# A change to a kernel

A Trainium2 kernel in raw Bass. Each change is traced through the code before it is run; then its result is given, and at the end why.

## The inputs

From the reference program:

~~~python
D_MODEL = 1024
BATCH = 1
SEQ = 512
DEPTH = 1
N_MIXERS = 2
N_HYENA_LAYERS = (DEPTH + N_MIXERS - 1) // N_MIXERS
N_NA_LAYERS = DEPTH // N_MIXERS
GRID_W = 64
RMS_EPS = 1e-6
HY_SHORT_CONV = 3
HY_EMB_DIM = 33
HY_N_BANDS = (HY_EMB_DIM - 1) // 2
HY_FILTER_WIDTH = 64
HY_FAST_DECAY_PCT = 0.3
HY_SLOW_DECAY_PCT = 1.5
HY_DECAY_TARGET = 1e-2
NA_HEADS = 16
NA_HEAD_DIM = D_MODEL // NA_HEADS
NA_KH = 8
NA_KW = 16
FFN_HIDDEN = -(-8 * D_MODEL // (3 * 256)) * 256
DEPTH_2 = 2
CHUNK = 64
N_MEM = 256
A_GROUPS = 4
A_GROUP_DIM = 128
A_WIDTH = A_GROUPS * A_GROUP_DIM
A_BLOCK = 128
FOX_HEADS = 8
FOX_HEAD_DIM = 64
FOX_WIDTH = FOX_HEADS * FOX_HEAD_DIM
Q_BLOCK = 128
POOL_WINDOWS = (2, 4, 8, 16)
POOL_GROUP_DIM = 128
POOL_WIDTH = len(POOL_WINDOWS) * POOL_GROUP_DIM
CONV_WIDTH = 512
CONV_K = 3
MIX_WIDTH = 1024
EVEN_IN = 2 * A_WIDTH + 3 * FOX_WIDTH + FOX_HEADS
ODD_IN = POOL_WIDTH + 3 * CONV_WIDTH
XA_HEADS = 4
XA_HEAD_DIM = 128
XA_WIDTH = XA_HEADS * XA_HEAD_DIM
def setup_inputs(seed=0):
    out = dict(first_inputs(seed))
    for name, value in second_inputs(seed + 1).items():
        if name != "x":
            out[name + "_2"] = value
    return out
def setup_inputs(seed=0):
    import zlib
    import numpy as np
    out = dict(_drawn_inputs(seed))
    spreads = {}
    factors = {'norm_ffn': 2.74,
     'hy_f_b1': 8.0,
     'hy_f_b2': 8.0,
     'hy_f_b3': 8.0,
     'hy_f_freq': 8.0,
     'g_xa_2': 8.0,
     'g_mem_2': 5.503,
     'xa_gq_2': 8.0,
     'xa_gk_2': 8.0,
     'e_g_qn_2': 6.017,
     'e_g_kn_2': 5.236,
     'o_s_pool_2': 2.932}
    for name, (base, spread) in spreads.items():
        noise = np.random.default_rng([zlib.crc32(name.encode()), seed]).standard_normal(out[name].shape)
        drawn = base * np.exp(spread * noise) if base else spread * noise
        out[name] = __import__('jax').numpy.asarray(drawn.astype(out[name].dtype))
    for name, factor in factors.items():
        out[name] = (out[name] * factor).astype(out[name].dtype)
    return out
~~~

## The kernel

This version passes the check below. Parts that the changes do not touch are left out, as marked.

~~~python
import math
from contextlib import ExitStack, contextmanager
import numpy as np
import concourse.bass as bass
from concourse import mybir
P = 128
T = 512
D = 1024
KT = D // P
TT = T // P
FF = -(-(8 * D) // (3 * 256)) * 256
FT = FF // P
# ... lines 13 to 25 left out
HALF = D // 2
# ... lines 27 to 101 left out
    def __init__(self, sem, step=1):
        self.sem, self.step, self.n, self.i, self.per = sem, step, 0, None, 0
# ... lines 104 to 106 left out
    def next(self, k=1):
        self.n += k
        return self.value()
@contextmanager
def counted_loop(eng, trips, counts):
# ... lines 112 to 116 left out
    for c, per in counts.items():
        assert c.n - start[c] == per, (c.sem, c.n - start[c], per)
        c.i, c.n = None, c.n + per * (trips - 1)
def build(nc, ins, out):
# ... lines 121 to 139 left out
    small = at("small", [P, 136])
# ... lines 141 to 187 left out
    s_hi = put("s_hi", [P, TT, HALF], F32R)
    s_lo = put("s_lo", [P, TT, HALF], F32R)
# ... lines 190 to 194 left out
    odd_part = late_h("odd_part", [P, 2, HALF])
    prod = late_h("prod", [P, 2, HALF])
    g_pm = at("g_pm", [P, 2, 2, 2, HALF], offset=tmp_at)
# ... lines 198 to 210 left out
    s_hi = [s_hi, at("s_hi1", [P, TT, HALF], F32R, offset=x_at)]
    s_lo = [s_lo, at("s_lo1", [P, TT, HALF], F32R, offset=x_at + 4 * TT * HALF)]
    x_again = at("x_again", [P, TT, D], offset=zpad_at)
    y_hi, y_lo, y_raw = [], [], []
    e_hi, e_lo, o_hi, o_lo = [[first, at(f"{name}1", [P, TT, HALF], F32R, offset=a_at + 4 * TT * HALF * i)]
                              for i, (name, first) in enumerate((("e_hi", e_hi), ("e_lo", e_lo), ("o_hi", o_hi), ("o_lo", o_lo)))]
    for half, start in enumerate((eo_at, a_at)):
# ... lines 218 to 243 left out
    assert pos[0] <= region + MIXED_AT
# ... lines 245 to 262 left out
    def turned(pt, p, qt, j=None):
        t, qs = pt[qt // 2][p % len(pt[qt // 2])], slice(qt % 2 * P, (qt % 2 + 1) * P)
# ... lines 265 to 280 left out
    assert pos[0] <= region + MIXED_AT
# ... lines 282 to 302 left out
    aux = ctx.enter_context(nc.psum_tensor("aux", [P, 4, 512], F32))
    def sem(name):
        return ctx.enter_context(nc.semaphore(name))
# ... lines 306 to 311 left out
    acc_free = sem("acc_free")
    aux_ready = sem("aux_ready")
    aux_free = sem("aux_free")
    act_input = sem("act_input")
    act_result = sem("act_result")
    act_step = sem("act_step")
    sine_ready = sem("sine_ready")
    z_ready, eo_formed, g_summed = sem("z_ready"), sem("eo_formed"), sem("g_summed")
    c_hi_ready, c_lo_ready = sem("c_hi_ready"), sem("c_lo_ready")
    late_eo_ready = sem("late_eo_ready")
    tap_sum = sem("tap_sum")
# ... lines 323 to 329 stand in the diff
    dve_step = sem("dve_step")
    out_done = sem("out_done")
    in_x = [sem(f"in_x{j}") for j in range(4)]
    in_ident, in_const, in_filter = sem("in_ident"), sem("in_const"), sem("in_filter")
    in_gain, in_param = sem("in_gain"), sem("in_param")
    in_half = [sem(f"in_half{h}") for h in range(2)]
# ... lines 336 to 342 left out
    assert DOWN[-1][1] == FT
# ... lines 344 to 347 left out
    mark, acc_mark = {}, {}
# ... lines 349 to 366 left out
    def half_inputs(eng, half):
        ch = slice(half * HALF, (half + 1) * HALF)
# ... lines 369 to 375 left out
    def _(pe):
        lo_seen, acc_freed, aux_freed = Count(w_lo_ready), Count(acc_free), Count(aux_free)
        inputs, squares, scaled = Count(pe_input), Count(sq_ready), Count(probs_scaled)
        n_acc, n_aux, scores = [0], [0], [0]
# ... lines 380 to 383 left out
        def open_acc(name=None):
            acc_mark[name] = n_acc[0]
            if n_acc[0] >= 4:
                pe.wait_ge(acc_free, acc_freed.next())
            n_acc[0] += 1
            return acc[:, (n_acc[0] - 1) % 4, :]
        def open_aux(name=None):
            if n_aux[0] >= 4:
                pe.wait_ge(aux_free, aux_freed.next())
            mark[name] = n_aux[0]
            n_aux[0] += 1
            return aux[:, (n_aux[0] - 1) % 4, :]
        def aux_result(name):
            pe.wait_ge(aux_free, mark[name] + 1)
# ... lines 398 to 409 left out
        def acc_result(name):
            pe.wait_ge(acc_free, acc_mark[name] + 1)
        def wide_block(r_hi, r_lo, kt=KT, outs=2, between=None, wait_from=KT, n=T, rows=P, name=None,
                       inside=None, each=None, low_from=KT):
# ... lines 414 to 434 left out
        def token_blocks(l_hi, l_lo, tiles, name=None, between=None, inside=None):
            banks = []
            for b in range(2):
                wh, wl = block_in(4, 512)
                for t in range(tiles):
# ... lines 440 to 443 left out
                    for k in range(4):
                        if t == 0 and k == 2:
                            second_half()
                        ts = slice(t * P, (t + 1) * P)
# ... lines 448 to 456 left out
        def stats(sums=sumsq, wait=True):
            if wait:
                pe.wait_ge(acc_free, n_acc[0] - 2)
            bank = open_aux("stats")
            nc.tensor.matmul(bank, ones[:, :], sums[:, :], start=True, stop=True).then_inc(aux_ready, 1)
        def stats_columns(*sums):
# ... lines 463 to 467 left out
            last.then_inc(aux_ready, 1)
        def transposes(name, parts, in_acc=False):
            bank = open_acc(name) if in_acc else open_aux(name)
            for j, part in enumerate(parts):
                n = part.shape[0]
                last = nc.tensor.transpose(bank[:, j * P:j * P + n], part, ident[0:n, 0:n])
            last.then_inc(acc_ready if in_acc else aux_ready, 1)
        def plain(name, l, r, rows=P, n=T):
            bank = open_aux(name)
            nc.tensor.matmul(bank[0:rows, 0:n], l, r, start=True, stop=True).then_inc(aux_ready, 1)
# ... lines 478 to 506 left out
        def taps(half, n):
# ... lines 508 to 511 left out
            for r in range(2):
# ... lines 513 to 516 left out
                nc.tensor.matmul(bank, h3[:, n * P:(n + 1) * P], f_wout[:, r, :], start=True, stop=True)\
                    .then_inc(aux_ready, 3 if last_taps and r else 1)
# ... lines 519 to 530 left out
        def signal(half, in_acc):
            for t in range(TT):
                par, j = t // 2, t % 2
                transposes(("s", half, t), [s_t[:, 4 * half + ct, 256 * j:256 * (j + 1)]
                                            .rearrange("c (n two) -> c two n", two=2)[:, par, :] for ct in range(4)],
                           in_acc=in_acc)
        def tap_norms():
            pe.wait_ge(tap_sum, 2 * TT)
# ... lines 539 to 544 stand in the diff
                                            start=True, stop=True)
            last.then_inc(aux_ready, 4)
        def forward(what, half, f, in_acc, middle=None):
            for par in range(2):
                if par and middle:
                    middle()
                for trig in range(2):
                    name = (what, half, f, 2 * par + trig)
                    if what == "G":
                        r_hi, r_lo = [tile[half] for tile in ((e_hi, e_lo), (o_hi, o_lo))[trig]]
                    else:
                        r_hi, r_lo = s_hi[half], s_lo[half]
                    bank = open_acc(name) if in_acc else open_aux(name)
                    cs = slice(256 * trig + P * f, 256 * trig + P * (f + 1))
                    for n in (2 * par, 2 * par + 1):
                        last = exact(bank, fwd_hi[:, n, cs], fwd_lo[:, n, cs], r_hi[:, n, :], r_lo[:, n, :],
                                     n == 2 * par, n == 2 * par + 1)
                    last.then_inc(acc_ready if in_acc else aux_ready, 1)
# ... lines 563 to 569 stand in the diff
                        ns = slice(256 * odd, 256 * (odd + 1))
                        for t in (j, 2 + j):
                            last = exact(banks[ct][:, ns], y_hi[half][:, 4 * odd + t, cs], y_lo[half][:, 4 * odd + t, cs],
                                         inv_hi[:, t, ns], inv_lo[:, t, ns], t == 0 and not odd, t == 3 and odd == 1)
                    if j == 1:
                        last.then_inc(acc_ready if in_acc else aux_ready, 1)
        pe.wait_ge(acc_free, 12)
        signal(0, False)
        fwd_hi, fwd_lo = block_in(TT, 512, whole=True)
        pe.wait_ge(eo_ready, 2 * TT)
        forward("G", 0, 0, True)
        tap_norms()
        aux_result(("s", 0, TT - 1))
        pe.wait_ge(acc_free, 24)
        forward("S", 0, 0, False, middle=lambda: signal(1, True))
        forward("G", 0, 1, True)
        forward("S", 0, 1, True)
        pe.wait_ge(eo_ready, 3 * TT)
        pe.wait_ge(late_eo_ready, TT)
        forward("G", 1, 0, False)
        acc_result(("s", 1, TT - 1))
        forward("S", 1, 0, False)
        forward("G", 1, 1, True)
# ... lines 593 to 603 left out
        def out_transposes(k, first):
            pe.wait_ge(acc_free, first + k + 1)
            transposes(("out", k), [x[:, k, t * P:(t + 1) * P] for t in range(TT)])
        def swiglu(last=False):
            wide_block(a_hi, a_lo, inside=stats, wait_from=0)
# ... lines 609 to 615 left out
            for pair in range(4):
                banks = []
                for k0, k1 in DOWN:
                    wh, wl = block_in(k1 - k0, 256)
                    for o in range(2):
                        if k0 == 0:
                            banks.append(open_acc())
                        cs = slice(o * P, (o + 1) * P)
# ... lines 624 to 644 left out
        def even_sums():
            pe.wait_ge(acc_free, n_acc[0] - 2)
            stats_columns(sumsq, tmp[4])
        def even_roots():
            operand()
            for first in (40, 44):
# ... lines 651 to 654 left out
                last.then_inc(aux_ready, 1)
        def gmlp(g):
# ... lines 657 to 660 left out
            last.then_inc(aux_ready, 1)
# ... lines 662 to 666 left out
        wide_block(a_hi, a_lo, inside=even_sums, wait_from=0)
# ... lines 668 to 670 left out
        token_blocks(a_hi, a_lo, TT, name="g")
# ... lines 672 to 678 left out
        token_blocks(a_hi, a_lo, TT, name="q", inside=gmlps)
# ... lines 680 to 683 left out
        token_blocks(a_hi, a_lo, TT, name="k", between=lambda: head_transposes("q", q_raw))
        token_blocks(a_hi, a_lo, TT, name="v", between=lambda: head_transposes("k", k_raw))
# ... lines 686 to 688 left out
        def mixed_values(p):
# ... lines 690 to 703 left out
            last.then_inc(aux_ready, 1)
# ... lines 705 to 733 left out
        banks = [open_acc(("mixed", o)) for o in range(2)]
# ... lines 735 to 752 left out
        def cross(layer):
# ... lines 754 to 757 left out
            def query_columns(first):
# ... lines 759 to 768 left out
                last.then_inc(aux_ready, 1 if first == 0 else 3)
# ... lines 770 to 784 left out
            def mix(h):
# ... lines 786 to 793 left out
                last.then_inc(aux_ready, 1)
# ... lines 795 to 852 left out
        wide_block(a_hi, a_lo, inside=stats, wait_from=0)
# ... lines 854 to 869 left out
    def _(dve):
        V = nc.vector
        acc_done, acc_read = Count(acc_ready), Count(acc_free)
        aux_done, aux_read = Count(aux_ready), Count(aux_free)
        to_act, from_act, to_pe, steps = Count(act_input), Count(act_result), Count(pe_input), Count(dve_step)
        n_acc, n_aux = [0], [0]
        inverted = Count(sums_inverted)
        taps_summed = Count(tap_sum)
        newest = [steps]
        def settle():
            if newest[0].n:
                dve.wait_ge(newest[0].sem, newest[0].value())
# ... lines 882 to 885 left out
        def step(ins):
            signal_with(ins, steps)
            settle()
        def for_act(ins):
            signal_with(ins, to_act)
        def for_pe(ins):
            signal_with(ins, to_pe)
        def acted(k=1):
            dve.wait_ge(act_result, from_act.next(k))
# ... lines 895 to 899 left out
        def free_acc(ins, again=False):
# ... lines 901 to 903 left out
        def take_aux():
            settle()
            dve.wait_ge(aux_ready, aux_done.next())
            n_aux[0] += 1
            return aux[:, (n_aux[0] - 1) % 4, :]
        def free_aux(ins, again=False):
# ... lines 910 to 955 left out
        def normed_sum(add, next_gain, after_second=None):
            late = []
            for k in range(KT):
                bank = take_acc()
                for_act(add(k, bank))
                settle()
# ... lines 962 to 971 left out
        for k in range(KT):
            bank, gain = take_aux(), par("norm_mix", k)
            acted()
            for_pe(V.scalar_tensor_tensor(a_lo[:, k, :], bank, gain, a_hi[:, k, :].bitcast(F32), ALU.mult, ALU.subtract))
            add_square(k, sumsq, tmp[k % 2], last=free_aux)
        free_aux(V.tensor_copy(param[:, :], take_aux()[:, 0:NCOL]), again=True)
        def layer_argument(j):
# ... lines 979 to 983 left out
            for part in TWO_PI:
                step(V.scalar_tensor_tensor(h, kbuf[:, :], -part, h, ALU.mult, ALU.add))
# ... lines 986 to 1001 left out
        def convolved(part, ct, e, bank):
            z, row = zbuf[e], part * KT + ct
            acted()
            step(V.scalar_tensor_tensor(bank, z[:, 1:T + 1], par("hy_conv_w", 24 + row), bank, ALU.mult, ALU.add))
            dst = (x0[:, ct, :], s_t[:, ct, :], bank)[part]
            ins = V.scalar_tensor_tensor(dst, z[:, 2:T + 2], par("hy_conv_w", 48 + row), bank, ALU.mult, ALU.add)
            if part == 2:
# ... lines 1009 to 1011 left out
        def taps(half, n):
            acted()
# ... lines 1014 to 1018 left out
            if half:
                dve.wait_ge(eo_ready, 2 * (n + 1))
            spare = 2 if (half, n) == (1, TT - 1) else 0
            aux_done.next(spare)
            aux_read.next(2 + spare)
            n_aux[0] += spare
            V.tensor_tensor(eo[:, 0, n, :], tap0[:, :], banks[1], ALU.add)
            signal_with(V.tensor_tensor(eo[:, 1, n, :], tap0[:, :], banks[1], ALU.subtract), pairs_formed)
        stats()
        for b in range(12):
            j, part = b // 3, b % 3
            bank = normed_z(part * KT + 2 * j, 0)
# ... lines 1031 to 1034 left out
            convolved(part, 2 * j, 0, bank)
            bank = normed_z(part * KT + 2 * j + 1, 1)
            convolved(part, 2 * j + 1, 1, bank)
        def take_four(in_acc):
            settle()
            done, count = (acc_done, n_acc) if in_acc else (aux_done, n_aux)
            dve.wait_ge(done.sem, done.next(4))
            assert count[0] % 4 == 0
            count[0] += 4
            return acc if in_acc else aux
        def free_four(ins, in_acc):
            freed = acc_read if in_acc else aux_read
# ... lines 1047 to 1057 stand in the diff
            V.tensor_tensor(g_pm[:, f, 1, :, :], banks[:, 0:2, :], odd_part[:, :, :], ALU.subtract)
            free_four(V.tensor_tensor(g_pm[:, f, 0, :, :], banks[:, 0:2, :], odd_part[:, :, :], ALU.add), in_acc)
        def both(bank):
            return bank.to_broadcast([P, 2, HALF])
        def signal_sums(in_acc, last=for_act):
            banks = take_four(in_acc)
            acted()
            step(V.tensor_tensor(banks[:, 2:4, :], banks[:, 0:2, :], odd_part[:, :, :], ALU.subtract))
            last(V.tensor_tensor(banks[:, 0:2, :], banks[:, 0:2, :], odd_part[:, :, :], ALU.add))
            settle()
        def sums_elsewhere(in_acc):
            done, freed, count = (acc_done, acc_read, n_acc) if in_acc else (aux_done, aux_read, n_aux)
# ... lines 1070 to 1096 stand in the diff
            k = 4 * half + ct
            bank = (take_acc() if in_acc else take_aux()).rearrange("p (two n) -> p two n", two=2)
            step(V.scalar_tensor_tensor(bank, bank, small[:, 32 + k:33 + k], by_parity(s_t[:, k, :]), ALU.mult, ALU.add))
            (free_acc if in_acc else free_aux)(V.tensor_tensor(by_parity(s_t[:, k, :]), bank, by_parity(x0[:, k, :]), ALU.mult))
        def gated_low(half, ct):
            k = 4 * half + ct
# ... lines 1103 to 1111 stand in the diff
                V.tensor_tensor(lo[1][:, n, :], eo[:, j, n, :], hi[1][:, n, :].bitcast(F32), ALU.subtract)\
                    .then_inc(late_eo_ready, 1)
        signal(1, True)
        signal_sums(False)
        sums_elsewhere(True)
        products(0, 0, False)
        signal_sums(True)
        products(0, 1, True)
        sums_elsewhere(False)
        signal_sums(False)
        products(1, 0, False)
# ... lines 1123 to 1128 stand in the diff
        gated(0, 0, False)
        for ct in range(1, 4):
            gated(0, ct, False)
            gated_low(0, ct - 1)
        gated_low(0, 3)
        for ct in range(4):
# ... lines 1135 to 1137 left out
        def hidden_pair(first):
            for j in range(2):
                free_acc(V.tensor_tensor(tmp[j][:, :], take_acc(), rstd[:, :], ALU.mult))
            for j in range(2):
                acted()
                free_acc(V.tensor_tensor(tmp[2 + j][:, :], take_acc(), rstd[:, :], ALU.mult), again=True)
                for_act(V.tensor_tensor(tmp[2 + j][:, :], tmp[2 + j][:, :], tmp[j][:, :], ALU.mult))
            for j in range(2):
                acted()
                halve(h_hi[:, first + j, :], h_lo[:, first + j, :], tmp[2 + j][:, :])
        def swiglu(finish):
            stats()
            hidden_pair(0)
            with counted_loop(dve, FT // 2 - 1, {acc_done: 4, acc_read: 4, to_act: 2, from_act: 4, to_pe: 2}) as i:
                hidden_pair(2 * i + 2)
            finish()
        def final_residual():
            gains = slice(COL["norm_final"], COL["norm_final"] + KT), slice(COL["g_mix_2"], COL["g_mix_2"] + KT)
            step(V.tensor_tensor(small[:, 80:80 + KT], param[:, gains[0]], param[:, gains[1]], ALU.mult))
            late = []
            for k in range(KT):
                bank = take_acc()
                for_act(V.tensor_tensor(x[:, k, :], x[:, k, :], bank, ALU.add))
                settle()
# ... lines 1162 to 1167 left out
            acted()
# ... lines 1169 to 1176 left out
        for j, ins in enumerate(newton(small[:, 40:48], small[:, 60:68], small[:, 68:76])):
            (for_pe if j == 2 else step)(ins)
            settle()
# ... lines 1180 to 1190 left out
        for t in range(TT):
            acted()
            step(V.tensor_reduce(row_small[:, 4 * t:4 * t + 4], tmp[t][:, :].rearrange("p (g c) -> p g c", g=4),
                                 axis=AX.X, op=ALU.add))
        root(row_small[:, 16:32], row_small[:, 0:16], P, (row_small[:, 32:48], row_small[:, 48:64]), psum=False, last=for_act)
        acc_read.next(TT)
        n_acc[0] += TT
        acc_done.next(TT)
        dve.wait_ge(acc_free, acc_read.value())
# ... lines 1200 to 1202 left out
        ins = V.tensor_tensor(gate[:, :], f_bank[0:8, :], rstd[0:8, :], ALU.mult)
        ins.then_inc(acc_free, 2)
        acc_read.next(2)
        newest[0] = acc_read
        settle()
        for_act(V.tensor_scalar(gate[:, :], gate[:, :], small[0:8, 0:1], None, ALU.add))
        step(V.memset(decay_r[:, :].bitcast(F32), 0.0))
        def decays():
            acted()
            f1 = tmp[4][0:8, :]
            step(V.scalar_tensor_tensor(gate[:, :], gate[:, :], 0.0, gate_log[:, :], ALU.min, ALU.subtract))
            step(V.tensor_tensor_scan(f1, ones[0:8, 0:1].to_broadcast([8, T]), gate[:, :], 0.0, ALU.mult, ALU.add))
            step(V.tensor_scalar(decay_r[0:8, :], f1, -1.0, None, ALU.mult))
            for r in (32, 96):
                step(V.scalar_tensor_tensor(decay_r[r:r + 8, :], f1, -1.0, decay_r[0:8, :].bitcast(F32), ALU.mult, ALU.subtract))
# ... lines 1218 to 1229 left out
        def normalized_heads(raw, first, end):
# ... lines 1231 to 1243 left out
            dve.wait_ge(acc_free, acc_read.next(end - first))
# ... lines 1245 to 1278 left out
        def next_aux():
            dve.wait_ge(aux_ready, aux_done.next())
# ... lines 1281 to 1283 left out
        for what, p, qt in FOX_DVE + [("O", PAIRS - 1, 0)]:
# ... lines 1285 to 1292 left out
            elif what == "R":
                dve.wait_ge(acc_free, exp_done[p, qt])
# ... lines 1295 to 1320 left out
        def cross(layer):
# ... lines 1322 to 1379 left out
            def inverse(h):
                dve.wait_ge(acc_free, exp_done[h])
# ... lines 1382 to 1391 left out
            def value_low(m):
# ... lines 1393 to 1397 left out
                else:
                    ins.then_inc(aux_free, 3)
# ... lines 1400 to 1496 left out
    def _(act):
        S = nc.scalar
        evac, results, steps, inputs = Count(acc_free), Count(act_result), Count(act_step), Count(act_input)
        outs_done, passed = Count(acc_ready), Count(w_passed)
        raw = [Count(r, 16) for r in raw_ready]
        n_split = [0]
        def split_next():
            b = n_split[0]
            if b >= len(block_outs):
                return
            act.wait_ge(raw_ready[b % 2], raw[b % 2].next())
            if b >= 2:
                outs = block_outs[b - 2]
                if outs:
                    act.wait_ge(acc_ready, outs_done.next(outs))
                else:
                    act.wait_ge(w_passed, passed.next())
            for half in BLK_HALVES:
                S.activation(w_hi[b % 2][:, half], w_raw[b % 2][:, half], ACT.Copy).then_inc(w_hi_ready, 1)
            n_split[0] += 1
        def result(ins):
            ins.then_inc(act_result, 1)
        def step(ins):
            ins.then_inc(act_step, 1)
            act.wait_ge(act_step, steps.next())
        def given(k=1):
            act.wait_ge(act_input, inputs.next(k))
        def evacuated(k=1):
            act.wait_ge(acc_free, evac.next(k))
        def new_x(k, gain, also=None):
# ... lines 1527 to 1529 left out
            result(S.activation(a_hi[:, k, :], x[:, k, :], ACT.Copy, scale=gain))
            if also:
                also(k)
            result(S.activation(bank, x[:, k, :], ACT.Square))
        def residual(gain, blocks=4, per=2, after_second=None):
            for b in range(blocks):
                for k in range(per * b, per * (b + 1)):
                    new_x(k, par(*gain(k)))
                    if k == per * (b + 1) - 1:
                        split_next()
# ... lines 1540 to 1543 left out
        def sine(j):
            act.wait_ge(aux_free, mark[("layer", j)] + 1)
            S.activation(h3[:, :] if j == 2 else hbuf[:, :], hbuf[:, :], ACT.Sin).then_inc(sine_ready, 1)
        for k in range(KT):
            if k == 2:
                split_next()
            n = mark[("x", k)]
            act.wait_ge(aux_ready, n + 1)
            if k >= 2:
                act.wait_ge(aux_free, n - 1)
            S.activation(tmp[k % 2][:, :], aux[:, n % 4, :], ACT.Square)
            if k == 0:
                act.wait_ge(aux_free, n)
            result(S.activation(a_hi[:, k, :], aux[:, n % 4, :], ACT.Copy, scale=par("norm_mix", k)))
        split_next()
        sine(0)
        def windows(half, n):
# ... lines 1561 to 1565 left out
            result(ins_)
        def even_odd_hi(half, n):
            S.activation(e_hi[half][:, n, :], eo[:, 0, n, :], ACT.Copy)
            S.activation(o_hi[half][:, n, :], eo[:, 1, n, :], ACT.Copy).then_inc(eo_hi_ready, 1)
        def tap_halves(half, n):
            last = mark[("taps", half, n, 1)]
# ... lines 1572 to 1575 left out
            S.activation(tap_abs[1][:, :], aux[:, last % 4, :], ACT.Abs)                .then_inc(aux_free, 4 if (half, n) == (1, TT - 1) else 2)
# ... lines 1577 to 1580 left out
        for b in range(12):
            j, part = b // 3, b % 3
            for e in range(2):
                if e:
                    if b == 0:
                        split_next()
                    if b in (1, 2):
                        sine(b)
                    if b - 1 in TAPS_AFTER:
                        tap_halves(*TAPS_AFTER[b - 1])
                row = part * KT + 2 * j + e
                act.wait_ge(z_ready, 2 * b + e + 1)
# ... lines 1593 to 1599 stand in the diff
        def banks_of(name):
            if name in acc_mark:
                act.wait_ge(acc_ready, acc_mark[name] + 1)
                return acc
            act.wait_ge(aux_ready, mark[name] + 1)
            return aux
        def freed(name):
            if name in acc_mark:
                act.wait_ge(acc_free, acc_mark[name] + 1)
# ... lines 1609 to 1619 stand in the diff
                S.activation(s_t[:, k, :], s_t[:, k, :], ACT.Copy, scale=par("hy_skip", k))
        def odd_copy(what, half, f):
            banks = banks_of((what, half, f, 3))
# ... lines 1623 to 1631 stand in the diff
                if odd:
                    freed(("S", half, f, 3))
                ts = slice(4 * odd + f, 4 * odd + 4, 2)
                S.activation(y_hi[half][:, ts, :], y_raw[half][:, ts, :], ACT.Copy).then_inc(y_hi_ready, 1)
        def gated_high(half, ct):
            freed(("y", half, ct))
            k = 4 * half + ct
            ins_ = S.activation(c_hi[:, k, :], s_t[:, k, :], ACT.Copy)
            result(ins_) if half == 0 else ins_.then_inc(c_hi_ready, 1)
        signal(0)
# ... lines 1642 to 1653 stand in the diff
        act.wait_ge(g_summed, 1)
        odd_copy("S", 0, 1)
        act.dma_start(x_again[:, :, :], ins["x"][0].rearrange("(t p) d -> p t d", p=P)).then_inc(in_x_again, 16)
        filter_copy(1, 0, False)
        act.wait_ge(g_summed, 2)
        odd_copy("S", 1, 0)
        spectrum_high(0, 1)
        filter_copy(1, 1, True)
        act.wait_ge(g_summed, 3)
        odd_copy("S", 1, 1)
        for k in range(KT):
            n = mark[("x again", k)]
            act.wait_ge(aux_ready, n + 1)
            S.activation(x[:, k, :], aux[:, n % 4, :], ACT.Copy).then_inc(aux_free, 1)
        spectrum_high(1, 0)
        split_next()
        spectrum_high(1, 1)
        for half in range(2):
            for ct in range(4):
                if (half, ct) == (1, 3):
                    split_next()
# ... lines 1675 to 1677 left out
        def hidden_pair(first):
            for j in range(2):
                if j:
                    split_next()
                evacuated()
                result(S.activation(tmp[j][:, :], tmp[j][:, :], ACT.Silu))
            for j in range(2):
                if j:
                    split_next()
                evac.next()
                given()
                result(S.activation(h_hi[:, first + j, :], tmp[2 + j][:, :], ACT.Copy))
        def swiglu(each):
            hidden_pair(0)
            before = n_split[0]
            with counted_loop(act, FT // 2 - 1, {raw[0]: 1, raw[1]: 1, outs_done: 4, evac: 4, inputs: 2}) as i:
                hidden_pair(2 * i + 2)
            n_split[0] = before + 2 * (FT // 2 - 1)
            for pair in range(4):
                split_next()
                split_next()
                for k in (2 * pair, 2 * pair + 1):
                    each(k)
                split_next()
# ... lines 1702 to 1710 left out
        split_next()
        for i in range(4):
            if i == 3:
                split_next()
            evacuated()
            S.activation(u_t[:, i, :], tmp[i][:, :], ACT.Gelu_apprx_tanh)
        S.activation(ident_r[:, :], ident, ACT.Copy)
        for i, scale in ((0, 0.0), (1, 1.0), (2, 0.0)):
            S.activation(masks[:, i * P:(i + 1) * P], c("mask", P) if scale else ident, ACT.Copy, scale=scale)
        act.wait_ge(in_even, 16 * 4)
        S.activation(sel_r[:, :], sel_raw[:, :], ACT.Copy)
        split_next()
        for t in range(TT):
            if t == TT - 1:
                split_next()
            n = acc_mark[("g", t)]
            act.wait_ge(acc_ready, n + 1)
            S.activation(g_tok[:, t, :], acc[:, n % 4, :], ACT.Gelu_apprx_tanh, scale=small[:, 40 + t:41 + t]).then_inc(acc_free, 1)
            act.wait_ge(acc_free, n + 1)
            result(S.activation(tmp[t][:, :], g_tok[:, t, :], ACT.Square))
        evac.next(TT)
        given()
        for t in range(TT):
            for g in range(4):
                v = g_tok[:, t, g * P:(g + 1) * P]
                ins_ = S.activation(v, v, ACT.Copy, scale=row_small[:, 16 + 4 * t + g:17 + 4 * t + g])
            ins_.then_inc(g_scaled, 1)
        split_next()
# ... lines 1739 to 1742 left out
        result(S.activation(gate_log[:, :], gate_log[:, :], ACT.Ln, bias=1.0))
        def spatial_high(g):
            act.wait_ge(aux_free, mark[("gmlp", g)] + 1)
            result(S.activation(ye_hi[:, g, :], u_t[:, g, :], ACT.Copy))
        def raw_squares(name, raw, first, end):
            for t in range(first, end):
                n = acc_mark[(name, t)]
                act.wait_ge(acc_ready, n + 1)
                result(S.activation(tmp[t][:, :], acc[:, n % 4, :], ACT.Square))
                act.wait_ge(acc_free, n)
                S.activation(raw[:, t, :], acc[:, n % 4, :], ACT.Copy).then_inc(acc_free, 1)
        def heads_high(name, hi, gain):
            for i in range(PAIRS):
                n = mark[(name, i)]
                act.wait_ge(aux_ready, n + 1)
# ... lines 1758 to 1782 left out
        for what, p, qt in FOX_PE + [("O", PAIRS - 1, 0)]:
            n = P * (qt + 1)
            if what == "S":
                given()
                for j in range(2):
# ... lines 1788 to 1790 left out
                    S.activation(prob_e[j][qt][:, :], bank, ACT.Exp, bias=small[:, 8 + i:9 + i],
                                 accum_out=small[:, 16 + i:17 + i]).then_inc(acc_free, 1)
            elif what == "T":
                for j in range(1 if qt < 2 else 2):
                    m = mark[("T", p, qt, j)]
                    act.wait_ge(aux_ready, m + 1)
                    result(S.activation(turned(pt_hi, p, qt, j), from_bank(aux[:, m % 4, :], qt), ACT.Copy))
            else:
                m = mark[("O", p)]
                act.wait_ge(aux_ready, m + 1)
# ... lines 1801 to 1803 left out
        def memory(layer):
# ... lines 1805 to 1809 left out
            for j in range(4):
                n = mark[("mem", layer, j)]
                act.wait_ge(aux_ready, n + 1)
# ... lines 1813 to 1819 left out
        def cross(layer):
# ... lines 1821 to 1824 left out
            def aux_bank(name):
                n = mark[name]
                act.wait_ge(aux_ready, n + 1)
# ... lines 1828 to 1832 left out
            def exponentials(h, parts=(0, 1)):
                for j in parts:
# ... lines 1835 to 1848 left out
                    ins_.then_inc(acc_free, 1)
# ... lines 1850 to 1858 left out
            split_next()
            query(0)
            query(1)
            split_next()
            for m in range(2):
                bank = aux_bank(("key", layer, m))
                result(S.activation(xk_hi[:, :, m * P:(m + 1) * P], bank.rearrange("p (h c) -> p h c", h=XH), ACT.Copy,
# ... lines 1866 to 1869 left out
            split_next()
            exponentials(1)
            split_next()
# ... lines 1873 to 1875 left out
            for m in range(2):
                act.wait_ge(values_ready, 2 * layer + m + 1)
                result(S.activation(xv_hi[:, m, :], aux[:, mark[("value", layer, m)] % 4, :], ACT.Copy,
# ... lines 1879 to 1885 left out
            split_next()
# ... lines 1887 to 1893 left out
        split_next()
        split_next()
        evac.next(4)
        for j in range(2):
            split_next()
            split_next()
            evac.next(4)
            if j == 0:
                for g in range(4):
                    n = mark[("pool", g)]
                    act.wait_ge(aux_ready, n + 1)
                    result(S.activation(yo_hi[:, g, :], aux[:, n % 4, :], ACT.Copy, scale=par("o_s_pool_2", g)))
            for e in range(2):
                if e and j == 0:
                    split_next()
                evacuated()
                result(S.activation(yo_hi[:, 4 + 2 * j + e, :], tmp[2 + e][:, :], ACT.Copy))
            if j:
                split_next()
# ... lines 1913 to 1917 left out
    def _(pool):
# ... lines 1919 to 1921 left out
        def lo_half(s):
            for half in BLK_HALVES:
                pool.wait_ge(w_hi_ready, hi_seen.next())
                nc.gpsimd.tensor_tensor(w_lo[s][:, half], w_raw[s][:, half], w_hi[s][:, half].bitcast(F32), ALU.subtract)\
                    .then_inc(w_lo_ready, 1)
        def add_taps(half, n):
            pool.wait_ge(aux_free, mark[("taps", half, n, 1)] + 1)
# ... lines 1929 to 1935 left out
        def even_odd_lo(half, n):
            pool.wait_ge(eo_hi_ready, eo_seen.next())
            for hi, lo, j in ((e_hi, e_lo, 0), (o_hi, o_lo, 1)):
                nc.gpsimd.tensor_tensor(lo[half][:, n, :], eo[:, j, n, :], hi[half][:, n, :].bitcast(F32), ALU.subtract)\
                    .then_inc(eo_ready, 1)
        steps, eo_seen = Count(pool_step), Count(eo_hi_ready)
        lo_half(0)
        lo_half(1)
        for b in range(12):
            if b - 1 in TAPS_AFTER:
                half, n = TAPS_AFTER[b - 1]
# ... lines 1947 to 1955 stand in the diff
                                        ALU.subtract).then_inc(y_lo_ready, 1)
        def filter_sums(half, f, freed, marks):
            pool.wait_ge(freed, marks[("G", half, f, 3)] + 1)
            nc.gpsimd.tensor_tensor(g_pm[:, f, 1, :, :], g_pm[:, f, 0, :, :], odd_part[:, :, :], ALU.subtract)
            nc.gpsimd.tensor_tensor(g_pm[:, f, 0, :, :], g_pm[:, f, 0, :, :], odd_part[:, :, :], ALU.add)\
                .then_inc(g_summed, 1)
# ... lines 1962 to 1967 stand in the diff
        spectrum_low(0, 1)
        filter_sums(1, 1, acc_free, acc_mark)
        spectrum_low(1, 0)
        lo_half(0)
        spectrum_low(1, 1)
        for ct in range(4):
            k = 4 + ct
            pool.wait_ge(c_hi_ready, ct + 1)
            nc.gpsimd.tensor_tensor(c_lo[:, k, :], s_t[:, k, :], c_hi[:, k, :].bitcast(F32), ALU.subtract).then_inc(c_lo_ready, 1)
        lo_half(1)
        def lo_blocks(first, end):
            if first % 2:
                lo_half(1)
                first += 1
            if end - first > 1:
                with counted_loop(pool, (end - first) // 2, {hi_seen: 4}):
                    for s in range(2):
                        lo_half(s)
            if end > first and end % 2:
                lo_half(0)
# ... lines 1988 to 2013 left out
    def _(sp):
# ... lines 2015 to 2089 left out
        for k in range(KT):
            sp.wait_ge(aux_free, mark[("out", k)] + 1)
# ... lines 2092 to 2101 left out
    arrays, ins = {}, {}
# ... lines 2103 to 2105 left out
        ins[name] = nc.dram_tensor(f"in_{name}", a.shape, _mybir.dt.from_np(a.dtype), kind="ExternalInput").ap()
# ... lines 2107 to 2110 left out
~~~

## The check

Each version is built for the chip and then run in the instruction-level simulator with its race detector on. The run must end, and the outputs must be finite and agree with the reference within bounds. A version can fail by a data race, a semaphore race, a deadlock, NaN or inf, wrong values, a read of memory that it has not written, or a refusal by the build. The simulator fills memory that was never written with NaN and refuses most reads of bytes that still belong to an earlier tile.

## Change 1, to the kernel above

~~~diff
--- before.py
+++ after.py
@@ -323,7 +323,7 @@
     eo_hi_ready = sem("eo_hi_ready")
     eo_ready = sem("eo_ready")
     y_hi_ready = sem("y_hi_ready")
-    y_lo_ready = sem("y_lo_ready")
+    y_lo_ready, y_lo_late = sem("y_lo_ready"), sem("y_lo_late")
     pool_step = sem("pool_step")
     sq_ready = sem("sq_ready")
     pe_input = sem("pe_input")
@@ -539,6 +539,7 @@
             for j in range(3):
                 open_aux(("no norm", j))
             bank = open_aux("norms")
+            assert mark["norms"] % 4 == 3
             for h, sums in enumerate((sumsq, sq)):
                 for ct in range(4):
                     last = nc.tensor.matmul(bank[:, 4 * h + ct:4 * h + ct + 1], sums[:, ct * P:(ct + 1) * P], ones[:, 0:1],
@@ -563,7 +564,10 @@
         def inverse(half, in_acc):
             banks = [open_acc(("y", half, ct)) if in_acc else open_aux(("y", half, ct)) for ct in range(4)]
             for j in range(2):
-                pe.wait_ge(y_lo_ready, 2 * (2 * half + j + 1))
+                last_part = (half, j) == (1, 1)
+                pe.wait_ge(y_lo_ready, 2 * (2 * half + j + 1) - last_part)
+                if last_part:
+                    pe.wait_ge(y_lo_late, 1)
                 for ct in range(4):
                     cs = slice(ct * P, (ct + 1) * P)
                     for odd in range(2):
@@ -1047,11 +1051,17 @@
             ins.then_inc(freed.sem, 4)
             freed.next(4)
             newest[0] = freed
+        def free_two(ins, in_acc):
+            freed = acc_read if in_acc else aux_read
+            ins.then_inc(freed.sem, 2)
+            freed.next(2)
+            newest[0] = freed
         def signal(half, in_acc):
             banks = take_four(in_acc)
-            acted()
-            free_four(V.tensor_tensor(s_lo[half][:, :, :], banks[:, :, :], s_hi[half][:, :, :].bitcast(F32), ALU.subtract),
-                      in_acc)
+            for b in (slice(0, 2), slice(2, 4)):
+                acted()
+                free_two(V.tensor_tensor(s_lo[half][:, b, :], banks[:, b, :], s_hi[half][:, b, :].bitcast(F32), ALU.subtract),
+                         in_acc)
         def filter_sums(f, in_acc):
             banks = take_four(in_acc)
             acted()
@@ -1070,27 +1080,30 @@
             done.next(4)
             freed.next(4)
             count[0] += 4
-        def products(half, f, in_acc, inside=None):
+        def products(half, f, in_acc):
             banks = acc if in_acc else aux
             raw = y_raw[half]
             if (half, f) != (0, 0):
                 dve.wait_ge(g_summed, 2 * half + f)
-            for sign in range(2):
-                if sign and inside:
-                    inside()
+            for sign in (1, 0):
                 b = 2 * sign
                 g = g_pm[:, f, sign, :, :]
                 step(V.tensor_tensor(prod[:, :, :], both(banks[:, b:b + 1, :]), g, ALU.mult))
                 step(V.tensor_tensor(banks[:, b:b + 2, :], both(banks[:, b + 1:b + 2, :]), g, ALU.mult))
-                re, im = (prod[:, 0, :], prod[:, 1, :]) if sign else (banks[:, 1, :], banks[:, 0, :])
+                re, im = (banks[:, 3, :], banks[:, 2, :]) if sign else (prod[:, 0, :], prod[:, 1, :])
                 V.tensor_tensor(re, prod[:, 0, :], banks[:, b + 1, :], ALU.subtract)
-                step(V.tensor_tensor(im, prod[:, 1, :], banks[:, b, :], ALU.add))
+                ins = V.tensor_tensor(im, prod[:, 1, :], banks[:, b, :], ALU.add)
+                if sign:
+                    step(ins)
+                else:
+                    free_two(ins, in_acc)
+                    settle()
             if f == 0:
                 dve.wait_ge(acc_ready, acc_mark[("G", half, 1, 3)] + 1)
-            V.tensor_tensor(raw[:, f, :], banks[:, 1, :], prod[:, 0, :], ALU.add)
-            for_act(V.tensor_tensor(raw[:, 2 + f, :], banks[:, 0, :], prod[:, 1, :], ALU.add))
-            V.tensor_tensor(raw[:, 4 + f, :], banks[:, 1, :], prod[:, 0, :], ALU.subtract)
-            free_four(V.tensor_tensor(raw[:, 6 + f, :], banks[:, 0, :], prod[:, 1, :], ALU.subtract), in_acc)
+            V.tensor_tensor(raw[:, f, :], prod[:, 0, :], banks[:, 3, :], ALU.add)
+            for_act(V.tensor_tensor(raw[:, 2 + f, :], prod[:, 1, :], banks[:, 2, :], ALU.add))
+            V.tensor_tensor(raw[:, 4 + f, :], prod[:, 0, :], banks[:, 3, :], ALU.subtract)
+            free_two(V.tensor_tensor(raw[:, 6 + f, :], prod[:, 1, :], banks[:, 2, :], ALU.subtract), in_acc)
         def by_parity(ap):
             return ap.rearrange("p (n two) -> p two n", two=2)
         def gated(half, ct, in_acc):
@@ -1103,9 +1116,12 @@
             acted()
             halve(c_hi[:, k, :], c_lo[:, k, :], s_t[:, k, :])
         signal(0, False)
-        norms = take_four(False)[:, 3, 0:8]
-        free_four(V.reciprocal(small[:, 32:40], norms), False)
         filter_sums(0, True)
+        aux_done.next(4)
+        aux_read.next(4)
+        n_aux[0] += 4
+        dve.wait_ge(aux_free, mark["norms"] + 1)
+        step(V.reciprocal(small[:, 32:40], small[:, 32:40]))
         for n in (2, 3):
             dve.wait_ge(eo_hi_ready, TT + n + 1)
             for hi, lo, j in ((e_hi, e_lo, 0), (o_hi, o_lo, 1)):
@@ -1123,6 +1139,10 @@
         sums_elsewhere(True)
         signal_sums(True, last=step)
         products(1, 1, True)
+        ts = slice(5, 8, 2)
+        dve.wait_ge(y_hi_ready, 8)
+        V.tensor_tensor(y_lo[1][:, ts, :], y_raw[1][:, ts, :], y_hi[1][:, ts, :].bitcast(F32), ALU.subtract)\
+            .then_inc(y_lo_late, 1)
         aux_done.next(KT)
         aux_read.next(KT)
         n_aux[0] += KT
@@ -1593,7 +1613,7 @@
                 evac.next()
                 result(S.activation(acc[:, (2 * b + e) % 4, :], zbuf[e][:, 0:T], ACT.Identity,
                                     bias=small[:, 104 + row:105 + row], scale=par("hy_conv_w", row)))
-            if b:
+            if 0 < b < 11:
                 split_next()
             if b in TAPS_AFTER:
                 windows(*TAPS_AFTER[b])
@@ -1609,11 +1629,13 @@
             else:
                 act.wait_ge(aux_free, mark[name] + 1)
         def signal(half):
-            banks = banks_of(("s", half, TT - 1))
-            if half:
-                act.wait_ge(eo_ready, 3 * TT)
-                act.wait_ge(late_eo_ready, TT)
-            result(S.activation(s_hi[half][:, :, :], banks[:, :, :], ACT.Copy))
+            for part in range(2):
+                banks = banks_of(("s", half, 2 * part + 1))
+                if half and part == 0:
+                    act.wait_ge(eo_ready, 3 * TT)
+                    act.wait_ge(late_eo_ready, TT)
+                b = slice(2 * part, 2 * part + 2)
+                result(S.activation(s_hi[half][:, b, :], banks[:, b, :], ACT.Copy))
         def skips(half):
             for ct in range(4):
                 k = 4 * half + ct
@@ -1623,9 +1645,10 @@
             result(S.activation(odd_part[:, :, :], banks[:, 2:4, :], ACT.Copy))
         def filter_copy(half, f, in_acc):
             given()
+            banks = banks_of(("G", half, f, 1))
+            S.activation(g_pm[:, f, 0, :, :], banks[:, 0:2, :], ACT.Copy).then_inc(acc_free if in_acc else aux_free, 2)
             banks = banks_of(("G", half, f, 3))
-            S.activation(g_pm[:, f, 0, :, :], banks[:, 0:2, :], ACT.Copy)
-            S.activation(odd_part[:, :, :], banks[:, 2:4, :], ACT.Copy).then_inc(acc_free if in_acc else aux_free, 4)
+            S.activation(odd_part[:, :, :], banks[:, 2:4, :], ACT.Copy).then_inc(acc_free if in_acc else aux_free, 2)
         def spectrum_high(half, f):
             given()
             for odd in range(2):
@@ -1642,12 +1665,15 @@
         even_odd_hi(1, 0)
         even_odd_hi(1, 1)
         odd_copy("G", 0, 0)
+        act.wait_ge(aux_ready, mark["norms"] + 1)
+        S.activation(small[:, 32:40], aux[:, mark["norms"] % 4, 0:8], ACT.Copy).then_inc(aux_free, 4)
         even_odd_hi(1, 2)
         even_odd_hi(1, 3)
         skips(0)
         freed(("G", 0, 0, 3))
         signal(1)
         odd_copy("S", 0, 0)
+        split_next()
         filter_copy(0, 1, True)
         skips(1)
         spectrum_high(0, 0)
@@ -1947,9 +1973,10 @@
                 add_taps(half, n)
                 if half == 0:
                     even_odd_lo(0, n)
-            lo_half(b % 2)
+            if b < 11:
+                lo_half(b % 2)
         def spectrum_low(half, f):
-            for odd in range(2):
+            for odd in range(1 if (half, f) == (1, 1) else 2):
                 ts = slice(4 * odd + f, 4 * odd + 4, 2)
                 pool.wait_ge(y_hi_ready, y_seen.next())
                 nc.gpsimd.tensor_tensor(y_lo[half][:, ts, :], y_raw[half][:, ts, :], y_hi[half][:, ts, :].bitcast(F32),
@@ -1962,6 +1989,7 @@
         y_seen = Count(y_hi_ready)
         for n in range(2):
             even_odd_lo(1, n)
+        lo_half(1)
         filter_sums(0, 1, acc_free, acc_mark)
         spectrum_low(0, 0)
         filter_sums(1, 0, aux_free, mark)
~~~

### Trace

1. The hunks, in order.
   - A new semaphore `y_lo_late`.
   - An assert that `norms` sits in aux bank 3.
   - `inverse` waits for one `y_lo_ready` fewer at (1,1), plus `y_lo_late`.
   - `free_two` is added, and the DVE `signal` frees banks 0-1, then 2-3.
   - `products` runs sign 1, then 0. It keeps sign 1 in banks 2-3 and sign 0 in `prod`, and frees 0-1 before 2-3.
   - The norms evacuation moves from DVE to ACT, into `small[:, 32:40]`.
   - DVE forms the last `y_lo` part.
   - The z-loop's last `split_next` and `lo_half` move later.
   - The ACT `signal` and `filter_copy` are split in two.
   - Pool's `spectrum_low(1,1)` does only odd 0.

2. y_lo counts. Pool increments `y_lo_ready` twice for three pairs and once for (1,1), 7 in all. `inverse` waits 2, 4, 6, then 8-1 = 7 with `y_lo_late` 1. Pool covers `slice(1,4,2)` and DVE covers `slice(5,8,2)`, which are disjoint. DVE's `y_hi_ready` 8 is ACT's last increment, which follows `for_act` in `products(1,1)`. ACT's `split_next` before it needs the forward block passed and its own block loaded. No cycle appears.

3. Weight splits. Splits before the z loop are two, one more comes at b=0, and b=1..10 bring the total to 13. The moved call is block 13, in slot 1. Its ACT place follows `odd_copy("S",0,0)`. Pool meets `lo_half(1)` after `even_odd_lo(1,1)`, so `eo_ready` already reaches 12 for ACT's `signal(1)`. The next Pool item, `filter_sums(0,1)`, waits for `filter_copy(0,1)`, which ACT issues after the split. The order of blocks is unchanged, and this closes.

4. Norms. `open_aux("norms")` waits for the fourth free of `s0`, so bank 3 is free when it is written. ACT waits `aux_ready` for mark+1, which the increment of 4 meets, then copies and adds 4 to `aux_free`. DVE waits for `mark["norms"] + 1` before the reciprocal, so `small[:, 32:40]` is written before it is read. PE cannot reuse the aux banks for S00 before ACT's increment. DVE's `filter_sums(0, True)` needs only G00 and `odd_copy`, so moving it ahead creates no cycle. The later DVE reciprocal wait covers the older `g_pm` writes on the in-order DVE.

5. Arithmetic of `products`. For sign 1, `prod` = bank 2 times g, and banks 2-3 = bank 3 times g. Then re goes to bank 3 and im to bank 2, each in place element by element. For sign 0, re goes to `prod[0]` and im to `prod[1]`. The final sums are sign 0 plus sign 1 and sign 0 minus sign 1, the same values as before. Each instruction takes one PSUM input, as the Trainium skill page on PSUM requires ("at most one tensor input from PSUM"). Banks 0-1 are dead at the first free.

6. Split `signal`. ACT gives two results and DVE takes two. ACT on banks 2-3 and DVE on banks 0-1 never share a bank. This closes.

7. Split `filter_copy` against inputs. DVE gives: A `signal_sums` of S00, B `products(0,0)`, C S01, D `products(0,1)`, E S10, F `products(1,0)`, G `products(1,1)`. ACT takes A `filter_copy(0,1)`, B, C `filter_copy(1,0)`, D, E `filter_copy(1,1)`, F, G. The earlier write to `g_pm` for (1,0) follows C, past `products(0,0)`; that for (1,1) follows E, past `products(0,1)`. Both close.

8. Are partial frees safe when two engines raise one semaphore? The acc order is G00, s1, G01, S01, G11, S11. After s1's half free, ACT's G01 frees need A, which is past both frees. After S01's half free, ACT's G11 frees need E, past both. The aux order is s0, norms, S00, G10, S10, x again. After S00's half free, ACT's G10 frees need C, past both. These close.

9. The remaining one is S10, then `x again`. Let base be `aux_free` before S10 is freed. `products(1,0)` adds 2 after sign 0, then waits for G11 in acc, does four operations and adds 2 more. With base+2, PE may open `x again` 0 and 1 in banks 0 and 1. ACT copies each with `.then_inc(aux_free, 1)` after waiting only for `aux_ready`.

10. Does anything hold ACT behind DVE's second free? ACT reaches that loop after `filter_copy(1,1)` (given E, before `products(1,0)`), `g_summed` 3 from Pool, and `odd_copy("S",1,1)` (S11 ready). S11's acc banks need G11's frees, which are ACT's. G11's banks need `products(0,1)`. Given F comes only in `spectrum_high(1,0)`, after the `x again` loop. So no printed line orders ACT's increments after DVE's second `free_two`.

11. Consequence. ACT's copies of k=0 and 1 can bring `aux_free` from base+2 to base+4. PE's open for `x again` 2 waits for base+3, and DVE's `settle` before the next `take_four` waits for base+4; either can be met by ACT's increments instead of DVE's. PE could then write bank 2 while DVE still reads `banks[:, 2, :]`. In the version before, `free_four` raised all 4 at once after the last read, so no ACT increment could come in between. Lines 593 to 603 of PE, where the `x again` transposes stand, are left out; an existing wait there could close it, and the diff adds none.

12. By likely timing, S11's matmuls outlast DVE's four remaining operations, so the values would probably be right. The fault would be one of unordered increments that a checker of orderings reports. The other moves close. The forecast is a semaphore race on `aux_free` at the S10 to `x again` turn, with real doubt because of the left-out PE lines.

Verdict before the run: it fails with a semaphore race (chance of passing: 50 in 100).

### Result

The version failed with a data race.

~~~text
RaceCondition: Single-core race (core 0)
WRITE(g_pm_89) without proper synchronization with prior op READ(tmp3_65) which is Pool instruction #54, but this WRITE is only synchronized with Pool instructions through #53.
Prior Instruction I-11581 :  PL TensorTensor wait:S[aux_free]>=30 out=[dt.float32@sq_69_set:[[512, 128], [1, 512]]] in=[dt.float32@sq_69_set:[[512, 128], [1, 512]], dt.float32@tmp3_65_set:[[512, 128], [1, 512]]] op=AluOpType.add  update:S[pool_step]++1
Current Instruction I-7667 : DVE TensorTensor wait:S[act_result]>=43 out=[dt.float32@g_pm_89_set+1024:[[4096, 128], [1, 1024]]] in=[dt.float32@acc_set:[[2048, 128], [1, 1024]], dt.float32@odd_part_87_set:[[1024, 128], [1, 1024]]] op=AluOpType.subtract 
~~~

## Trying a fix

The Pool read is instruction #54, `sq` plus `tmp3`, behind `aux_free` 30, likely the first add of `add_taps(1, 3)`. The DVE write is `filter_sums(0, True)`: `g_pm` starts at `tmp_at`, and elements 1024 to 2047 are the third and fourth 512-element tiles, so `tmp3` if the tiles are contiguous. Moving the norms off DVE removed `take_four(False)`, whose `aux_ready` wait came after `tap_norms` and its `tap_sum` wait. `act_result` 43 proves ACT's work and what ACT had waited for, and that does not include this add. A repair needs that Pool add before that write; `tap_sum` at `2 * TT` supplies it and keeps DVE free of the norms matmuls. `filter_copy(0, 1)` already follows ACT's norms wait. Separately, steps 9 to 11 show `x again` frees unordered with the second free of S10, so ACT waits for that free.

~~~diff
--- before.py
+++ after.py
@@ -1117,4 +1117,5 @@
             halve(c_hi[:, k, :], c_lo[:, k, :], s_t[:, k, :])
         signal(0, False)
+        dve.wait_ge(tap_sum, 2 * TT)
         filter_sums(0, True)
         aux_done.next(4)
@@ -1688,4 +1689,5 @@
         act.wait_ge(g_summed, 3)
         odd_copy("S", 1, 1)
+        freed(("S", 1, 0, 3))
         for k in range(KT):
             n = mark[("x again", k)]
~~~

The `tap_sum` wait is the one PE already makes before it reads `sq`, and Pool's adds need nothing later from DVE, so it adds no cycle. The ACT wait needs only `products(1, 0)`, whose inputs ACT has issued by then. The main doubt is the left-out increments of `tap_sum`, then another reader of the `tmp` tiles or a further count race that the first message hid. Passing is more likely than not. Chance of passing: 77 in 100.

The patched version passed the check.

The pass confirms that `tap_sum` at `2 * TT` orders Pool's add before DVE's first `g_pm` write; its increments stand in left-out lines (the patched version was not run on a chip). This cures the fault and keeps the norms off DVE, giving up only the overlap of that write with the tap sums. The ACT line `freed(("S", 1, 0, 3))` was not tested alone, so its need is not proven. A wait for the norms before `filter_sums(0, True)` would also serve, with more order.

## Why change 1 failed

A write needs an ordering after every earlier read of the same bytes by another engine. The message names the pair, `tmp3` read by Pool and `g_pm` written by DVE, and `offset=tmp_at` fits their sharing bytes. Before the change PE's `pe.wait_ge(tap_sum, 2 * TT)` reached DVE through the norms. The Trainium skill's architecture page calls unsynchronised concurrent access to one memory a real hazard. On a chip DVE could overwrite the bytes before Pool read them, giving wrong norms.

The trace in hindsight. Step 4 went wrong. It says "DVE's `filter_sums(0, True)` needs only G00 and `odd_copy`, so moving it ahead creates no cycle", testing the move for deadlock only and not listing what the removed norms wait had ordered. Its remark that the later reciprocal wait "covers the older `g_pm` writes" holds only for their completion on the in-order DVE. It does not place those writes after Pool's reads. The printed `g_pm = at("g_pm", ..., offset=tmp_at)` and `pe.wait_ge(tap_sum, 2 * TT)` in `tap_norms` show what was at stake. Step 7 checked the `g_pm` writes only for (1,0) and (1,1), and no step checked the first write against earlier readers of its bytes. Step 12's "The other moves close" is false for the same reason.

Steps 9 to 11 named a second weakness, on `aux_free` between S10 and `x again`. An uncounted increment is safe when it is ordered after the wait or after the increments that the wait counted, and no printed line of the failing version gives ACT's copies either order. The patched version makes ACT wait for the second free of S10. The failing run stopped at the data race, and no run had the first cure without that wait, so the semaphore race was neither shown nor ruled out. Step 12 ranked it first only because the other was missed.

To carry over. When a call that waited on a semaphore is moved behind another or removed, list every ordering it gave the later reads and writes on that engine. Include buffers that share bytes through `offset=`, and check the first write to them.
